# A change to a kernel

A Trainium2 kernel in raw Bass. Each change is traced through the code before it is run; then its result is given, and at the end why.

## The inputs

From the reference program:

~~~python
D_MODEL = 1024
BATCH = 1
SEQ = 1024
DEPTH = 2
ROPE_THETA = 10000.0
NORM_EPS = 1e-6
Q_BLOCK = 128
DIFF_HEADS = 4
DIFF_HEAD_DIM = 64
DIFF_QK_WIDTH = DIFF_HEADS * 2 * DIFF_HEAD_DIM
DIFF_WIDTH = DIFF_HEADS * 2 * DIFF_HEAD_DIM
DIFF_SUBLN_EPS = 1e-5
MLA_HEADS = 4
MLA_NOPE_DIM = 64
MLA_ROPE_DIM = 32
MLA_V_DIM = 64
MLA_Q_RANK = 256
MLA_KV_RANK = 128
MLA_WIDTH = MLA_HEADS * MLA_V_DIM
RET_HEADS = 4
RET_QK_DIM = 64
RET_V_DIM = 64
RET_CHUNK = 128
RET_QK_WIDTH = RET_HEADS * RET_QK_DIM
RET_WIDTH = RET_HEADS * RET_V_DIM
RET_GN_EPS = 1e-6
MIX_WIDTH = DIFF_WIDTH + MLA_WIDTH + RET_WIDTH
IN_SIZES = (DIFF_QK_WIDTH, DIFF_QK_WIDTH, DIFF_WIDTH,
            MLA_Q_RANK, MLA_KV_RANK, MLA_ROPE_DIM,
            RET_QK_WIDTH, RET_QK_WIDTH, RET_WIDTH, RET_WIDTH)
IN_COLS = sum(IN_SIZES)
FFN_HIDDEN = -(-8 * D_MODEL // (3 * 256)) * 256
kernel_name = "hybrid_diff_mla_retention_block"
_drawn_inputs = setup_inputs
def setup_inputs(seed: int = 0) -> dict:
    key = jax.random.key(seed)
    ks = jax.random.split(key, 24)
    f32 = jnp.float32
    L = DEPTH
    def dense(k, shape, fan_in):
        return jax.random.normal(k, shape, f32) * (fan_in ** -0.5)
    def gain(k, shape):
        return 1.0 + 0.01 * jax.random.normal(k, shape, f32)
    x = jax.random.normal(ks[0], (BATCH, SEQ, D_MODEL), f32)
    positions = (jnp.arange(SEQ, dtype=jnp.int32)[None, :]
                 + jax.random.randint(ks[1], (BATCH, 1), 0, 1024, dtype=jnp.int32))
    return {
        "x": x,
        "positions": positions,
        "attn_norm": gain(ks[2], (L, D_MODEL)),
        "w_in": dense(ks[3], (L, D_MODEL, IN_COLS), D_MODEL),
        "diff_lam_q1": 0.1 * jax.random.normal(ks[4], (L, DIFF_HEAD_DIM), f32),
        "diff_lam_k1": 0.1 * jax.random.normal(ks[5], (L, DIFF_HEAD_DIM), f32),
        "diff_lam_q2": 0.1 * jax.random.normal(ks[6], (L, DIFF_HEAD_DIM), f32),
        "diff_lam_k2": 0.1 * jax.random.normal(ks[7], (L, DIFF_HEAD_DIM), f32),
        "diff_subln": gain(ks[8], (L, 2 * DIFF_HEAD_DIM)),
        "mla_q_norm": gain(ks[9], (L, MLA_Q_RANK)),
        "mla_w_uq": dense(ks[10], (L, MLA_Q_RANK, MLA_HEADS * (MLA_NOPE_DIM + MLA_ROPE_DIM)), MLA_Q_RANK),
        "mla_kv_norm": gain(ks[11], (L, MLA_KV_RANK)),
        "mla_w_ukv": dense(ks[12], (L, MLA_KV_RANK, MLA_HEADS * (MLA_NOPE_DIM + MLA_V_DIM)), MLA_KV_RANK),
        "ret_gn_w": gain(ks[13], (L, RET_WIDTH)),
        "ret_gn_b": 0.01 * jax.random.normal(ks[14], (L, RET_WIDTH), f32),
        "w_out": dense(ks[15], (L, MIX_WIDTH, D_MODEL), MIX_WIDTH),
        "ffn_norm": gain(ks[16], (L, D_MODEL)),
        "w_gate": dense(ks[17], (L, D_MODEL, FFN_HIDDEN), D_MODEL),
        "w_up": dense(ks[18], (L, D_MODEL, FFN_HIDDEN), D_MODEL),
        "w_down": dense(ks[19], (L, FFN_HIDDEN, D_MODEL), FFN_HIDDEN),
        "final_norm": gain(ks[20], (D_MODEL,)),
    }
def setup_inputs(seed=0):
    import zlib
    import numpy as np
    out = dict(_drawn_inputs(seed))
    spreads = {}
    factors = {'attn_norm': 3.706,
     'diff_subln': 7.842,
     'mla_q_norm': 8.0,
     'mla_kv_norm': 8.0,
     'ret_gn_w': 8.0,
     'ret_gn_b': 8.0,
     'ffn_norm': 6.233,
     'final_norm': 5.914}
    for name, (base, spread) in spreads.items():
        noise = np.random.default_rng([zlib.crc32(name.encode()), seed]).standard_normal(out[name].shape)
        drawn = base * np.exp(spread * noise) if base else spread * noise
        out[name] = jnp.asarray(drawn.astype(out[name].dtype))
    for name, factor in factors.items():
        out[name] = (out[name] * factor).astype(out[name].dtype)
    return out
~~~

## The kernel

This version passes the check below. Parts that the changes do not touch are left out, as marked.

~~~python
import math
from contextlib import ExitStack
import numpy as np
import concourse.bass as bass
from concourse import mybir
F32 = mybir.dt.float32
F32R = mybir.dt.float32r
I32 = mybir.dt.int32
ALU = mybir.AluOpType
ACT = mybir.ActivationFunctionType
AX_X = mybir.AxisListType.X
P = 128
# ... lines 13 to 15 left out
T = SEQ // P
KD = D // P
DESC = range(T - 1, -1, -1)
DIFF_HEADS, DIFF_DIM = 4, 64
MLA_HEADS, NOPE, ROPE, MLA_V = 4, 64, 32, 64
# ... lines 21 to 27 left out
GM = GROUP // P
# ... lines 29 to 40 left out
CH_DIFF, CH_MLA, CH_UKV, CH_RET, CH_OUT, CHUNKS = 0, 4, 5, 6, 8, 10
Z_MLA, Z_RET, Z_UNITS = 4 * T, 5 * T, 7 * T
ROPE_RET = 4 * T
ATT_UNITS = DIFF_HEADS * T + MLA_HEADS * T
# ... lines 45 to 48 left out
PARTS = 4
# ... lines 50 to 54 left out
def diff_rings():
    ring, after = 2 * KD, {}
# ... lines 57 to 67 left out
PER = dict(
# ... lines 69 to 72 left out
    s_done=2 * DIFF_HEADS * T + MLA_HEADS * T, s_max=2 * DIFF_HEADS * T + MLA_HEADS * T,
    s_exp=2 * DIFF_HEADS * T + MLA_HEADS * T,
    inv_sum=ATT_UNITS, lam_ratio=DIFF_HEADS * T, p_ready=DIFF_HEADS * T, pv_done=ATT_UNITS, o_free=ATT_UNITS,
# ... lines 76 to 78 left out
    m_qrope=T,
# ... lines 80 to 112 left out
def hybrid_block_kernel(nc, x, positions, attn_norm, w_in, diff_lam_q1, diff_lam_k1, diff_lam_q2, diff_lam_k2,
# ... lines 114 to 121 left out
    KB = 1024
    HT, WSLOT, XREG, EREG, MREG, CREG = 0, 64 * KB, 128 * KB, 160 * KB, 176 * KB, 200 * KB
    def sb(name, shape, dt, at):
        return nc.alloc_sbuf_tensor_at(name, shape, dt, offset=base + at)
# ... lines 126 to 131 left out
    slots = [WSLOT, WSLOT + 32 * KB]
# ... lines 133 to 150 left out
    mv_hi = sb("mv_hi", [P, T, MLA_HEADS, MLA_V], F32R, XREG + 16 * KB)
    mv_lo = sb("mv_lo", [P, T, MLA_HEADS, MLA_V], F32R, XREG + 24 * KB)
    pt_hi = sb("pt_hi", [P, T, P], F32R, EREG)
# ... lines 154 to 159 stand in the diff
    d_mx = [sb(f"d_mx{i}", [P, P], F32, MREG + 16 * KB + 512 * i) for i in range(2)]
    square_out = sb("square_out", [P, P], F32, MREG + 17 * KB)
    m_q = sb("m_q", [P, T, MLA_HEADS, MLA_QK], F32, MREG)
    m_k = sb("m_k", [P, T, MLA_HEADS, MLA_QK], F32, MREG + 12 * KB)
# ... lines 164 to 168 left out
    mq_a = sb("mq_a", [P, MLA_HEADS, 2, 16], F32, EREG + 5120)
    mq_b = sb("mq_b", [P, MLA_HEADS, 2, 16], F32, EREG + 5632)
# ... lines 171 to 231 left out
    m_mx = [keep(f"m_mx{i}", [P, MLA_V]) for i in range(2)]
# ... lines 233 to 243 left out
    exp_sum = small(2, 2)
    inv_sum = small(2, 2)
# ... lines 246 to 263 left out
    with ctx:
        ctx.enter_context(nc.allow_non_contiguous_dma(reason="columns of gains and positions, a few KB"))
        banks = ctx.enter_context(nc.psum_tensor("banks", [P, 8, 512], F32))
        S = {name: ctx.enter_context(nc.semaphore(name)) for name in PER}
# ... lines 268 to 271 left out
        Z_BANK, O_BANK = 4, 7
        def z_bank(u):
            return O_BANK if u < T and u % 2 else Z_BANK
        TR_BANKS = (5, 6)
        NORM_BANKS = (4, 5, 6, 7)
        RET_INNER, RET_STATE, RET_OUT = (0, 1), 7, (2, 3)
        def tokens(t, n=1):
            return slice(t * P, (t + n) * P)
        def tile_of(unit):
# ... lines 281 to 287 stand in the diff
            sp.dma_start(consts[:], const_dram).then_inc(S["const_in"], 16)
            sp.dma_start(ident[:], const_dram[:, C_IDENT:C_IDENT + P]).then_inc(S["const_in"], 16)
            sp.dma_start(xz[:], const_dram[:, C_XZ:C_XZ + 8]).then_inc(S["const_in"], 16)
            sp.dma_start(cd[:], const_dram[:, C_CD:C_CD + 2]).then_inc(S["const_in"], 16)
            sp.dma_start(pos_int[:], positions.rearrange("b (t p) -> p (b t)", p=P)).then_inc(S["pos_in"], 16)
            sp.dma_start(X[:], x[0].rearrange("(t p) d -> p t d", p=P)).then_inc(S["x_in"], 16)
            const2 = const_dram[:, C_LAM:C_LAM + 2 * DEPTH].rearrange("p (l c) -> l p c", l=DEPTH)
            mixed = mixed_dram.rearrange("(t p) d -> t p d", p=P)
            with sp.Fori(0, DEPTH) as L:
                def arrives(dst, src, name):
                    sp.dma_start(dst, src).then_inc(S[name], 16)
# ... lines 299 to 311 left out
                def load_ret(p):
                    load_columns(CH_RET + p, w_ret[p][2], [COL_RET + i * RET_W + p * P for i in range(4)], P)
# ... lines 314 to 335 left out
                def store_mixed(ready, n, t, col, width, tile, unit):
                    sp.wait_ge(S[ready], L * PER[ready] + n)
                    arrives(mixed[t][:, col:col + width], tile, f"mix_out{unit % 2}")
                next_chunk(0)
                for h in range(DIFF_HEADS):
                    for t in DESC:
                        a = h * T + (T - 1 - t)
                        store_mixed("o_free", a + 1, t, h * P, P, d_mx[a % 2][:], a)
                        if t == 2 and h + 1 < DIFF_HEADS:
                            next_chunk(h + 1)
                sp.wait_ge(S["z_done"], L * PER["z_done"] + Z_MLA + T)
                load_ret(0)
                for h in range(MLA_HEADS):
# ... lines 349 to 358 stand in the diff
                sp.wait_ge(S["x_saved"], L * PER["x_saved"] + 16)
                arrives(X[:], x_dram.rearrange("(t p) d -> p t d", p=P), "x_back")
                for p in range(RET_PAIRS):
                    for t in range(T):
                        n = p * T + t
                        if t == T - 2:
                            sp.wait_ge(S["z_done"], L * PER["z_done"] + Z_RET + (p + 1) * T)
                            load_out(p)
                        store_mixed("r_mx", n + 1, t, MIX_RET + p * P, P, r_mx[n % 2][:], n)
                sp.wait_ge(S["mix_out0"], L * PER["mix_out0"] + PER["mix_out0"])
                sp.wait_ge(S["mix_out1"], L * PER["mix_out1"] + PER["mix_out1"])
                for half in range(2):
                    if half:
                        sp.wait_ge(S["tr_done"], L * PER["tr_done"] + RING - 3 * 2 * KD + 2 * KD + KD)
# ... lines 373 to 398 left out
        def _(pe):
# ... lines 400 to 403 left out
            def products(bank, pairs, first=True, last=True):
                mm = None
                for i, (lhsT, rhs) in enumerate(pairs):
                    mm = pe.matmul(bank, lhsT, rhs, start=first and i == 0, stop=last and i == len(pairs) - 1)
                return mm
            def split(a, b):
                return [(a[0], b[0]), (a[0], b[1]), (a[1], b[0])]
            with pe.Fori(0, DEPTH) as L:
                ring, freed = [0], [0]
                def ring_empty():
                    if ring[0] > freed[0]:
                        pe.wait_ge(S["tr_free"], L * PER["tr_free"] + ring[0])
                    freed[0] = ring[0]
# ... lines 417 to 430 left out
                def project(u, t, chunk, w, n, parts=(0, 1)):
# ... lines 432 to 439 left out
                    for part in parts:
                        pairs = [pair for k in range(part * KD // 2, (part + 1) * KD // 2) for pair in
# ... lines 442 to 473 left out
                def transpose_probs(tile, t):
                    for b in range(0, t + 1, 4):
                        bank = take_ring()
                        for kb in range(b, min(b + 4, t + 1)):
                            tr = pe.transpose(bank[:, tokens(kb - b)], tile[:, tokens(kb)], ident[:])
                        tr.then_inc(S["tr_done"], 1)
# ... lines 480 to 485 left out
                def diff_output(a):
# ... lines 487 to 494 left out
                    pairs = []
# ... lines 496 to 518 left out
                def mla_up(t):
# ... lines 520 to 527 left out
                    if u >= 2:
                        pe.wait_ge(S["u_free"], L * PER["u_free"] + u - 1)
                        pe.wait_ge(S["m_nope"], L * PER["m_nope"] + u - 1)
                    if u == 0:
                        pe.wait_ge(S["s_exp"], L * PER["s_exp"] + 2 * DIFF_HEADS * T)
                    ring_empty()
                    pairs = [pair for k in range(2) for pair in
                             split((ct_hi[:, k, :], ct_lo[:, k, :]), (w_uq[0][:, k, :], w_uq[1][:, k, :]))]
# ... lines 536 to 555 stand in the diff
                        products(SCORE[j % 2][:, c:c + n],
                                 split((mq_hi[:, tokens(t)], mq_lo[:, tokens(t)]), (mk_hi[:, c:c + n], mk_lo[:, c:c + n])),
# ... lines 558 to 574 stand in the diff
                    if s >= 1:
# ... lines 576 to 590 stand in the diff
                    bank = take_ring()
                    pe.transpose(bank[:, tokens(0)], r_rot[n % 2][:, 0:2, :].rearrange("p a d -> p (a d)"), ident[:])
                    pe.transpose(bank[:, tokens(1)], r_rot[n % 2][:, 2:4, :].rearrange("p a d -> p (a d)"), ident[:])
                    pe.transpose(bank[:, tokens(2)], r_xzt[n % 2][:, 0:2, :].rearrange("p a d -> p (a d)"), ident[:])\
                        .then_inc(S["tr_done"], 1)
                    ret_ready[n] = ring[0]
                ret_ready = {}
                def ret_inner(p, t):
                    n = p * T + t
                    pe.wait_ge(S["tr_free"], L * PER["tr_free"] + ret_ready[n])
                    if n >= 1:
                        pe.wait_ge(S["r_at"], L * PER["r_at"] + n)
                    hi, lo = rt_hi[n % 2], rt_lo[n % 2]
# ... lines 604 to 616 left out
                def ret_output(p, t):
# ... lines 618 to 626 left out
                    for j in range(2):
                        at_ = slice(64 * j, 64 * j + 64)
                        pairs = split((r_at_hi[:, tokens(j)], r_at_lo[:, tokens(j)]), (rv_hi[n % 3][:, at_], rv_lo[n % 3][:, at_]))
                        if t >= 1:
                            pairs += split((rt_hi[n % 2][at_, 2, :], rt_lo[n % 2][at_, 2, :]),
                                           (r_st_hi[(t - 1) % 2][at_, at_], r_st_lo[(t - 1) % 2][at_, at_]))
                        mm = products(banks[:, RET_OUT[j], 0:64], pairs)
                    mm.then_inc(S["ro_done"], 1)
                for n in range(2 * T + 2):
                    if 1 <= n <= 2 * T:
                        ret_transpose((n - 1) // T, (n - 1) % T)
                    if n >= 2:
                        ret_inner((n - 2) // T, (n - 2) % T)
# ... lines 640 to 645 stand in the diff
                pe.wait_ge(S["z_free"], L * PER["z_free"] + Z_UNITS)
                ring_empty()
                transpose_rows("mix_in", (16, 32))
                ring_empty()
                pe.wait_ge(S["r_on"], L * PER["r_on"] + 2 * T)
                for c in range(2):
                    pe.wait_ge(S["w_hi"], L * PER["w_hi"] + CH_OUT + c + 1)
                    pe.wait_ge(S["w_lo"], L * PER["w_lo"] + CH_OUT + c + 1)
                    for t in range(T):
# ... lines 655 to 657 left out
                        pairs = [pair for k in range(KD) for pair in
                                 split((ht_hi[:, k, tokens(t)], ht_lo[:, k, tokens(t)]), (w_o[c][0][:, k, :], w_o[c][1][:, k, :]))]
                        products(banks[:, q % 4, :], pairs).then_inc(S["out_done"], 1)
                transpose_rows("n_xn", (T + 4, 2 * T))
                assert ring[0] == RING
                pe.wait_ge(S["tr_free"], L * PER["tr_free"] + RING)
                pe.wait_ge(S["out_add"], L * PER["out_add"] + 2 * T)
                pe.sem_inc(S["passed"], 1)
                with pe.Fori(0, GROUPS) as g:
                    for m in range(GM):
                        pe.wait_ge(S["f_hi"], L * PER["f_hi"] + g * 3 + (m + 1))
                        pe.wait_ge(S["f_lo"], L * PER["f_lo"] + g * 3 + (m + 1))
                        for half in range(2):
# ... lines 671 to 673 left out
                            for gate_or_up in range(2):
                                pairs = []
# ... lines 676 to 683 left out
                    for t in range(T):
                        if t % 4 == 0:
                            pe.wait_ge(S["f_act"], L * PER["f_act"] + g * 4 + (3 + t // 4))
                        for c in range(2):
                            q = 2 * t + c
                            pe.wait_ge(S["d_add"], L * PER["d_add"] + g * 2 * T + (q - 3 + ADD_CREDIT))
                            pairs = [pair for m in range(GM) for pair in
# ... lines 691 to 694 left out
        def _(act):
# ... lines 696 to 702 left out
            with act.Fori(0, DEPTH) as L:
                ring = [0]
# ... lines 705 to 731 left out
                def weights(chunk, parts=range(PARTS)):
                    if chunk < CH_MLA:
                        w, n = w_diff[chunk % 2], 3 * (chunk // 2 + 1)
                    elif chunk == CH_MLA:
                        w, n = w_mla, 7
                    elif chunk == CH_UKV:
                        act.wait_ge(S["w_gain"], L * PER["w_gain"] + 1)
                        return round_weights(chunk, 16 * 10, [(w_uq[0][:], w_uq[2][:]), (w_ukv[0][:], w_ukv[2][:])], 2)
                    elif chunk < CH_OUT:
                        w, n = w_ret[chunk % 2], (11, 14)[chunk % 2]
                    else:
                        w, n = w_o[chunk % 2], (12, 15)[chunk % 2]
                    step = KD // PARTS
                    round_weights(chunk, 16 * n, [(w[0][:, i * step:(i + 1) * step, :], w[2][:, i * step:(i + 1) * step, :])
                                                  for i in parts])
                def diff_v(u):
                    if 0 <= u < DIFF_UNITS:
                        act.wait_ge(S["z_done"], L * PER["z_done"] + u + 1)
                        if u >= V_SLOTS:
                            act.wait_ge(S["pv_done"], L * PER["pv_done"] + u - V_SLOTS + 1)
                        act.activation(dv_hi[u % V_SLOTS][:], banks[:, z_bank(u), 2 * P:3 * P], ACT.Copy).then_inc(S["v_hi"], 1)
                def diff_qk(u):
                    t = tile_of(u)
                    r = round_ring()
                    bank = banks[:, TR_BANKS[r % 2], :].rearrange("p (a m n) -> p a m n", a=2, m=2)
                    act.activation(dq_hi[:, :, tokens(t)], bank[:, 0], ACT.Copy, scale=DIFF_SCALE)
                    act.activation(dk[:, :, tokens(t)], bank[:, 1], ACT.Copy).then_inc(S["tr_hi"], 1)
                def exponentials(j, dst, a, m, t):
# ... lines 760 to 772 stand in the diff
                        return
                    act.wait_ge(S["pv_done"], L * PER["pv_done"] + a + 1)
                    if a >= 1:
                        act.wait_ge(S["o_sq"], L * PER["o_sq"] + a)
                    act.activation(square_out[:], banks[:, O_BANK, 0:P], ACT.Square, scale=inv_sum[:, a % 2, 0:1],
                                   accum_out=o_ss[:, a % 2:a % 2 + 1]).then_inc(S["o_sq"], 1)
                def diff_exponentials(a):
                    if 0 <= a < DIFF_UNITS:
                        for m in range(2):
                            if a >= 2:
                                act.wait_ge(S["pv_done"], L * PER["pv_done"] + a - 1)
                            exponentials(2 * a + m, expo[a % 2][:, m, 0:(tile_of(a) + 1) * P], a, m, tile_of(a))
# ... lines 785 to 805 left out
                def mla_squares(t):
                    u = T - 1 - t
                    act.wait_ge(S["z_done"], L * PER["z_done"] + Z_MLA + u + 1)
                    if u == 0:
                        act.wait_ge(S["pv_done"], L * PER["pv_done"] + DIFF_HEADS * T)
                    else:
                        act.wait_ge(S["m_sq"], L * PER["m_sq"] + u)
                    act.activation(m_square[:], banks[:, Z_BANK, 0:Q_RANK], ACT.Square, accum_out=m_ss[:, u % 2, 0:1]).then_inc(S["m_sq2"], 1)
# ... lines 814 to 816 left out
                def mla_up(t):
                    u = T - 1 - t
                    r = round_ring()
                    if u >= 1:
                        act.wait_ge(S["u_done"], L * PER["u_done"] + u)
                    act.activation(ct_hi[:].rearrange("p b n -> p (b n)"), banks[:, TR_BANKS[r % 2], 0:3 * P], ACT.Copy).then_inc(S["tr_hi"], 1)
                    act.wait_ge(S["u_done"], L * PER["u_done"] + u + 1)
                    if u == 0:
                        act.wait_ge(S["mix_out0"], L * PER["mix_out0"] + 16 * DIFF_HEADS * T // 2)
                        act.wait_ge(S["mix_out1"], L * PER["mix_out1"] + 16 * DIFF_HEADS * T // 2)
                    qb = banks[:, 2 * (u % 2), 0:MLA_HEADS * MLA_QK].rearrange("p (h d) -> p h d", h=MLA_HEADS)
                    kvb = banks[:, 2 * (u % 2) + 1, :].rearrange("p (h d) -> p h d", h=MLA_HEADS)
# ... lines 829 to 835 stand in the diff
                    act.activation(mk_hi[:, tokens(t)], bank[:, P:2 * P], ACT.Copy).then_inc(S["tr_hi"], 1)
                for s in range(T + 1):
                    if s < T:
# ... lines 839 to 857 stand in the diff
                    if n == 0:
                        act.wait_ge(S["pv_done"], L * PER["pv_done"] + ATT_UNITS)
                    if n >= 3:
# ... lines 861 to 888 left out
                for n in range(2 * T + 2):
                    if 1 <= n <= 2 * T:
                        ret_high(n - 1)
                    if n >= 2:
# ... lines 893 to 900 stand in the diff
                    square_rows(1, t, "out_add", T + t + 1)
                high_rows(ffn_gain)
# ... lines 903 to 920 left out
        def _(dve):
# ... lines 922 to 947 left out
            with dve.Fori(0, DEPTH) as L:
                ring = [0]
# ... lines 950 to 959 left out
                def low_rows(half, gain):
                    for k in range(KD):
# ... lines 962 to 964 left out
                        hi = ht_hi[:, k, at_].bitcast(F32)
                        if gain is None:
                            lo = dve.tensor_tensor(ht_lo[:, k, at_], bank, hi, ALU.subtract)
                        else:
                            lo = dve.scalar_tensor_tensor(ht_lo[:, k, at_], bank, gain[:, k:k + 1], hi, ALU.mult, ALU.subtract)
# ... lines 970 to 1005 left out
                def diff_low(u):
# ... lines 1007 to 1012 left out
                    dve.tensor_tensor(low, bank[64:P, 1], low.bitcast(F32), ALU.subtract).then_inc(S["tr_free"], 1)
                def negated_max(j, a, m, t):
                    dve.wait_ge(S["s_done"], L * PER["s_done"] + j + 1)
                    dve.tensor_reduce(neg_max[:, a % 2, m:m + 1], SCORE[j % 2][:, 0:(t + 1) * P], AX_X, ALU.max, negate=True)\
                        .then_inc(S["s_max"], 1)
                def combine(a):
                    t = tile_of(a)
                    b = a % 2
                    dve.wait_ge(S["s_exp"], L * PER["s_exp"] + 2 * a + 2)
                    dve.reciprocal(inv_sum[:, b, :], exp_sum[:, b, :]).then_inc(S["inv_sum"], 1)
                    dve.wait_ge(S["inv_sum"], L * PER["inv_sum"] + a + 1)
                    dve.scalar_tensor_tensor(ratio[:, b:b + 1], exp_sum[:, b, 0:1], neg_lam[:], inv_sum[:, b, 1:2],
                                             ALU.mult, ALU.mult).then_inc(S["lam_ratio"], 1)
                    dve.wait_ge(S["lam_ratio"], L * PER["lam_ratio"] + a + 1)
                    e = expo[b]
# ... lines 1028 to 1039 stand in the diff
                    dve.wait_ge(S["o_rr"], L * PER["o_rr"] + a + 1)
                    if a >= 2:
                        dve.wait_ge(S[f"mix_out{a % 2}"], L * PER[f"mix_out{a % 2}"] + 16 * (a // 2))
                    dve.scalar_tensor_tensor(d_mx[a % 2][:], banks[:, O_BANK, 0:P], o_rr[:, a % 2:a % 2 + 1], subln[:],
                                             ALU.mult, ALU.mult).then_inc(S["o_free"], 1)
                def diff_maxima(a):
                    if 0 <= a < DIFF_UNITS:
                        for m in range(2):
                            negated_max(2 * a + m, a, m, tile_of(a))
# ... lines 1049 to 1064 left out
                def mla_latents(t):
# ... lines 1066 to 1074 left out
                    if u >= 1:
                        dve.wait_ge(S["tr_done"], L * PER["tr_done"] + ring[0] + 1)
# ... lines 1077 to 1079 left out
                def mla_up(t):
                    u = T - 1 - t
                    r = low_ring()
                    dve.tensor_tensor(ct_lo[:].rearrange("p b n -> p (b n)"), banks[:, TR_BANKS[r % 2], 0:3 * P],
                                      ct_hi[:].rearrange("p b n -> p (b n)").bitcast(F32), ALU.subtract).then_inc(S["tr_free"], 1)
                    dve.wait_ge(S["m_nope"], L * PER["m_nope"] + u + 1)
                    qb = banks[:, 2 * (u % 2), 0:MLA_HEADS * MLA_QK].rearrange("p (h d) -> p h d", h=MLA_HEADS)
                    kvb = banks[:, 2 * (u % 2) + 1, :].rearrange("p (h d) -> p h d", h=MLA_HEADS)
                    qr = qb[:, :, NOPE:].rearrange("p h (s d) -> p h s d", s=2)
                    if u >= 1:
                        dve.wait_ge(S["m_qrope"], L * PER["m_qrope"] + u)
                    dve.tensor_tensor(mq_a[:], qr, cos_m[:, t, :].unsqueeze(1).unsqueeze(1).to_broadcast([P, MLA_HEADS, 2, 16]), ALU.mult)
# ... lines 1092 to 1131 stand in the diff
                    bank = banks[:, Z_BANK, :]
                    if n >= 2:
                        dve.wait_ge(S["rope_sum"], L * PER["rope_sum"] + ROPE_RET + n - 1)
                    rotate(bank[:, 0:2 * P], r_ab[n % 2][0], r_ab[n % 2][1], t).then_inc(S["rope_ab"], 1)
                    dve.tensor_tensor(rv_lo[n % 3][:], bank[:, 2 * P:3 * P], rv_hi[n % 3][:].bitcast(F32), ALU.subtract)\
# ... lines 1137 to 1139 left out
                def ret_low(n):
                    r = low_ring()
                    dve.tensor_tensor(rt_lo[n % 2][:].rearrange("p b n -> p (b n)"), banks[:, TR_BANKS[r % 2], 0:3 * P],
                                      rt_hi[n % 2][:].rearrange("p b n -> p (b n)").bitcast(F32), ALU.subtract).then_inc(S["tr_free"], 1)
# ... lines 1144 to 1224 left out
        def _(pool):
# ... lines 1226 to 1229 left out
            with pool.Fori(0, DEPTH) as L:
# ... lines 1231 to 1241 left out
                def weights(chunk, parts=range(PARTS)):
                    if chunk == CH_UKV:
                        pool.wait_ge(S["w_hi"], L * PER["w_hi"] + PARTS * (chunk + 1))
                        pool.tensor_tensor(w_uq[1][:], w_uq[2][:], w_uq[0][:].bitcast(F32), ALU.subtract)
                        pool.tensor_tensor(w_ukv[1][:], w_ukv[2][:], w_ukv[0][:].bitcast(F32), ALU.subtract).then_inc(S["w_lo"], 1)
                        return
                    w = (w_diff[chunk % 2] if chunk < CH_MLA else w_mla if chunk == CH_MLA else
                         w_ret[chunk % 2] if chunk < CH_OUT else w_o[chunk % 2])
                    step = KD // PARTS
                    for i in parts:
                        pool.wait_ge(S["w_hi"], L * PER["w_hi"] + PARTS * chunk + i + 1)
                        k = slice(i * step, (i + 1) * step)
                        st = pool.tensor_tensor(w[1][:, k, :], w[2][:, k, :], w[0][:, k, :].bitcast(F32), ALU.subtract)
                        if i == PARTS - 1:
                            st.then_inc(S["w_lo"], 1)
# ... lines 1257 to 1292 left out
                def mla_roots(t):
# ... lines 1294 to 1302 left out
                    if u == 0:
                        pool.wait_ge(S["pv_done"], L * PER["pv_done"] + DIFF_HEADS * T)
                        pool.wait_ge(S["mix_out0"], L * PER["mix_out0"] + 16 * DIFF_HEADS * T // 2)
                        pool.wait_ge(S["mix_out1"], L * PER["mix_out1"] + 16 * DIFF_HEADS * T // 2)
                    pool.tensor_tensor(m_k[:, t, :, NOPE:], mk_a[:].rearrange("p s d -> p (s d)").unsqueeze(1).to_broadcast([P, MLA_HEADS, ROPE]),
                                       mk_b[:].rearrange("p s d -> p (s d)").unsqueeze(1).to_broadcast([P, MLA_HEADS, ROPE]), ALU.add)\
                        .then_inc(S["m_krope"], 1)
                def mla_q_rotation(t):
                    u = T - 1 - t
                    pool.wait_ge(S["m_qab"], L * PER["m_qab"] + u + 1)
                    pool.tensor_tensor(m_q[:, t, :, NOPE:], mq_a[:].rearrange("p h s d -> p h (s d)"), mq_b[:].rearrange("p h s d -> p h (s d)"),
                                       ALU.add).then_inc(S["m_qrope"], 1)
                for s in range(T + 1):
                    if s < T:
                        mla_roots(T - 1 - s)
# ... lines 1318 to 1324 stand in the diff
                    b = n % 2
                    if n == 0:
                        pool.wait_ge(S["pv_done"], L * PER["pv_done"] + ATT_UNITS)
# ... lines 1328 to 1332 left out
                    pool.tensor_tensor(r_xzt[b][:], r_rot[b][:], xz[:, n // T, :].unsqueeze(2).to_broadcast([P, 4, 64]), ALU.mult)\
# ... lines 1334 to 1337 left out
                def ret_inner(n):
                    pool.wait_ge(S["r_athi"], L * PER["r_athi"] + n + 1)
                    pool.tensor_tensor(r_at_lo[:], r_at[:], r_at_hi[:].bitcast(F32), ALU.subtract).then_inc(S["r_atlo"], 1)
# ... lines 1341 to 1345 left out
                def ret_norm(n):
# ... lines 1347 to 1357 left out
                    if n >= 2:
                        pool.wait_ge(S[f"mix_out{b}"], L * PER[f"mix_out{b}"] + 16 * (ATT_UNITS // 2 + n // 2))
                    pool.tensor_tensor(r_mx[b][:], r_norm[b][:], gn_w[:, cols], ALU.mult).then_inc(S["r_gw"], 1)
# ... lines 1361 to 1363 left out
                    pool.tensor_tensor(r_mx[b][:], r_mx[b][:], r_gate[n % 3][:], ALU.mult).then_inc(S["r_mx"], 1)
                ret_ring = RING - 2 * 2 * KD - 2 * T
                for n in range(2 * T + 2):
                    if n >= 2:
                        ret_inner(n - 2)
                    if n < 2 * T:
# ... lines 1370 to 1377 stand in the diff
                    for i, w in enumerate((w_gu[0], w_gu[1], w_dn)):
                        pool.wait_ge(S["f_hi"], L * PER["f_hi"] + g * 3 + (i + 1))
                        pool.tensor_tensor(w[1][:], w[2][:], w[0][:].bitcast(F32), ALU.subtract).then_inc(S["f_lo"], 1)
            for half in range(2):
                cols = slice(4 * half, 4 * half + 4)
                pool.wait_ge(S["f_sq"], 4 * half + 4)
                pool.tensor_scalar(row_ms[:, cols], row_ss[:, cols], 1.0 / D, NORM_EPS, ALU.mult, ALU.add).then_inc(S["f_ms"], 1)
# ... lines 1385 to 1408 left out
~~~

## The check

Each version is built for the chip and then run in the instruction-level simulator with its race detector on. The run must end, and the outputs must be finite and agree with the reference within bounds. A version can fail by a data race, a semaphore race, a deadlock, NaN or inf, wrong values, a read of memory that it has not written, or a refusal by the build. The simulator fills memory that was never written with NaN and refuses most reads of bytes that still belong to an earlier tile.

## Change 1, to the kernel above

~~~diff
--- before.py
+++ after.py
@@ -154,6 +154,8 @@
     pt_lo = sb("pt_lo", [P, T, P], F32R, EREG + 4 * KB)
     expo = [sb("expo0", [P, 2, SEQ], F32, EREG + 8 * KB), sb("expo1", [P, 2, SEQ], F32, MREG)]
     mexpo = [sb(f"mexpo{i}", [P, SEQ], F32, EREG + (8 + 4 * i) * KB) for i in range(2)]
+    mpt_hi = [pt_hi, sb("mpt_hi1", [P, T, P], F32R, slots[1])]
+    mpt_lo = [pt_lo, sb("mpt_lo1", [P, T, P], F32R, slots[1] + 4 * KB)]
     rope_a = [sb(f"rope_a{i}", [P, 4, 2, 32], F32, MREG + (8 + i) * KB) for i in range(2)]
     rope_b = [sb(f"rope_b{i}", [P, 4, 2, 32], F32, MREG + (10 + i) * KB) for i in range(2)]
     qk_rot = [sb(f"qk_rot{i}", [P, 4, 2, 64], F32, MREG + (12 + 2 * i) * KB) for i in range(2)]
@@ -281,7 +283,10 @@
             return T - 1 - unit % T
         DIFF_UNITS = DIFF_HEADS * T
         qk_ring = diff_rings()
-        STEPS = range(T + 2)
+        MLA_UNITS = MLA_HEADS * T
+        MLA_STEPS = range(-T, MLA_UNITS + 3)
+        def o_bank(a):
+            return (Z_BANK, O_BANK)[a % 2]
         block = ctx.enter_context(nc.Block())
         @block.sync
         def _(sp):
@@ -349,10 +354,8 @@
                     for t in DESC:
                         a = DIFF_HEADS * T + h * T + (T - 1 - t)
                         store_mixed("o_free", a + 1, t, MIX_MLA + h * MLA_V, MLA_V, m_mx[a % 2][:], a)
-                        if h == 0 and t == T - 1:
-                            sp.wait_ge(S["u_done"], L * PER["u_done"] + T)
-                            load_ret(1)
                 sp.wait_ge(S["pv_done"], L * PER["pv_done"] + ATT_UNITS)
+                load_ret(1)
                 arrives(decay[:], decay_dram.rearrange("p (a n) -> p a n", a=RET_PAIRS), "ret_in")
                 arrives(gn_w[:], ret_gn_w[L].partition_broadcast(P), "ret_in")
                 arrives(gn_b[:], ret_gn_b[L].partition_broadcast(P), "ret_in")
@@ -536,20 +539,21 @@
                     products(banks[:, 2 * (u % 2), 0:MLA_HEADS * MLA_QK], pairs)
                     products(banks[:, 2 * (u % 2) + 1, :], split((ct_hi[:, 2, :], ct_lo[:, 2, :]), (w_ukv[0][:], w_ukv[1][:])))\
                         .then_inc(S["u_done"], 1)
-                mqk_ready = {}
-                def mla_transpose(h, t):
+                def mla_transpose(u):
+                    h, t = u // T, tile_of(u)
                     if h == 0:
-                        pe.wait_ge(S["m_qrope"], L * PER["m_qrope"] + T - t)
-                        pe.wait_ge(S["m_krope"], L * PER["m_krope"] + T - t)
+                        pe.wait_ge(S["m_qrope"], L * PER["m_qrope"] + u + 1)
+                        pe.wait_ge(S["m_krope"], L * PER["m_krope"] + u + 1)
                     bank = take_ring()
                     pe.transpose(bank[0:MLA_QK, 0:P], m_q[:, t, h, :], ident[:])
                     pe.transpose(bank[0:MLA_QK, P:2 * P], m_k[:, t, h, :], ident[:]).then_inc(S["tr_done"], 1)
-                    mqk_ready[h] = ring[0]
-                def mla_scores(h, t):
-                    a = h * T + (T - 1 - t)
-                    j = 2 * DIFF_HEADS * T + a
-                    if t == T - 1:
-                        pe.wait_ge(S["tr_free"], L * PER["tr_free"] + mqk_ready[h])
+                    mqk_ring[u] = ring[0]
+                mqk_ring, mp_ring = {}, {}
+                def mla_scores(a):
+                    t = tile_of(a)
+                    j = 2 * DIFF_UNITS + a
+                    if a % T == 0:
+                        pe.wait_ge(S["tr_free"], L * PER["tr_free"] + mqk_ring[a + T - 1])
                     pe.wait_ge(S["s_exp"], L * PER["s_exp"] + j - 1)
                     for c in range(0, (t + 1) * P, 512):
                         n = min(512, (t + 1) * P - c)
@@ -558,17 +562,23 @@
                                  last=c + n != (t + 1) * P)
                     pe.matmul(SCORE[j % 2][:, tokens(t)], ident_r[:], mask_r[:], start=False, stop=True)\
                         .then_inc(S["s_done"], 1)
-                def mla_output(h, t):
-                    a = h * T + (T - 1 - t)
-                    j = 2 * DIFF_HEADS * T + a
-                    pe.wait_ge(S["s_exp"], L * PER["s_exp"] + j + 1)
-                    transpose_probs(mexpo[a % 2], t)
-                    pe.wait_ge(S["o_free"], L * PER["o_free"] + DIFF_HEADS * T + a)
-                    pe.wait_ge(S["u_free"], L * PER["u_free"] + T)
-                    ring_empty()
+                def mla_probs(a):
+                    if 0 <= a < MLA_UNITS:
+                        pe.wait_ge(S["s_exp"], L * PER["s_exp"] + 2 * DIFF_UNITS + a + 1)
+                        transpose_probs(mexpo[a % 2], tile_of(a))
+                        mp_ring[a] = ring[0]
+                def mla_output(a):
+                    if not 0 <= a < MLA_UNITS:
+                        return
+                    h, t = a // T, tile_of(a)
+                    pe.wait_ge(S["o_free"], L * PER["o_free"] + DIFF_UNITS + a - 1)
+                    if mp_ring[a] > freed[0]:
+                        pe.wait_ge(S["tr_free"], L * PER["tr_free"] + mp_ring[a])
+                        freed[0] = mp_ring[a]
+                    hi, lo = mpt_hi[a % 2], mpt_lo[a % 2]
                     pairs = [pair for kb in range(t + 1) for pair in
-                             split((pt_hi[:, kb, :], pt_lo[:, kb, :]), (mv_hi[:, kb, h, :], mv_lo[:, kb, h, :]))]
-                    products(banks[:, O_BANK, 0:MLA_V], pairs).then_inc(S["pv_done"], 1)
+                             split((hi[:, kb, :], lo[:, kb, :]), (mv_hi[:, kb, h, :], mv_lo[:, kb, h, :]))]
+                    products(banks[:, o_bank(a), 0:MLA_V], pairs).then_inc(S["pv_done"], 1)
                 for s in range(T + 1):
                     if s < T:
                         mla_latents(T - 1 - s)
@@ -576,15 +586,15 @@
                         mla_up(T - s)
                 pe.wait_ge(S["u_free"], L * PER["u_free"] + T)
                 pe.wait_ge(S["m_nope"], L * PER["m_nope"] + T)
-                for h in range(-1, MLA_HEADS):
-                    for s in STEPS:
-                        t = T - 1 - s
-                        if h >= 0 and s < T:
-                            mla_scores(h, t)
-                        if h + 1 < MLA_HEADS and 1 <= s <= T:
-                            mla_transpose(h + 1, t + 1)
-                        if h >= 0 and 1 <= s <= T:
-                            mla_output(h, t + 1)
+                for a in MLA_STEPS:
+                    if 0 <= a < MLA_UNITS and a % T:
+                        mla_scores(a)
+                    mla_probs(a - 1)
+                    if a + T < MLA_UNITS:
+                        mla_transpose(a + T)
+                    mla_output(a - 2)
+                    if 0 <= a < MLA_UNITS and a % T == 0:
+                        mla_scores(a)
                 def ret_transpose(p, t):
                     n = p * T + t
                     pe.wait_ge(S["r_xz"], L * PER["r_xz"] + n + 1)
@@ -640,6 +650,7 @@
                     if n < 2 * T:
                         if n == 0:
                             pe.wait_ge(S["s_exp"], L * PER["s_exp"] + PER["s_exp"])
+                            pe.wait_ge(S["o_free"], L * PER["o_free"] + PER["o_free"])
                         project(Z_RET + n, n % T, CH_RET + n // T, w_ret[n // T], 512)
                     if n >= 2:
                         ret_output((n - 2) // T, (n - 2) % T)
@@ -760,13 +771,13 @@
                     act.wait_ge(S["s_max"], L * PER["s_max"] + j + 1)
                     act.activation(dst, SCORE[j % 2][:, 0:(t + 1) * P], ACT.Exp, bias=neg_max[:, a % 2, m:m + 1],
                                    accum_out=exp_sum[:, a % 2, m:m + 1]).then_inc(S["s_exp"], 1)
-                def high_probs(a, t):
+                def high_probs(a, t, hi=pt_hi, behind=0):
                     for b in range(0, t + 1, 4):
                         r = round_ring()
                         n = min(4, t + 1 - b)
                         if a >= 1:
-                            act.wait_ge(S["pv_done"], L * PER["pv_done"] + a)
-                        act.activation(pt_hi[:, b:b + n, :], banks[:, TR_BANKS[r % 2], 0:n * P].rearrange("p (b n) -> p b n", n=P),
+                            act.wait_ge(S["pv_done"], L * PER["pv_done"] + a - behind)
+                        act.activation(hi[:, b:b + n, :], banks[:, TR_BANKS[r % 2], 0:n * P].rearrange("p (b n) -> p b n", n=P),
                                        ACT.Copy).then_inc(S["tr_hi"], 1)
                 def diff_square(a):
                     if not 0 <= a < DIFF_UNITS:
@@ -829,7 +840,8 @@
                     act.activation(mv_hi[:, t], kvb[:, :, NOPE:], ACT.Copy).then_inc(S["m_vhi"], 1)
                     act.activation(m_q[:, t, :, 0:NOPE], qb[:, :, 0:NOPE], ACT.Copy)
                     act.activation(m_k[:, t, :, 0:NOPE], kvb[:, :, 0:NOPE], ACT.Copy).then_inc(S["m_nope"], 1)
-                def mla_qk(h, t):
+                def mla_qk(u):
+                    t = tile_of(u)
                     r = round_ring()
                     bank = banks[0:MLA_QK, TR_BANKS[r % 2], :]
                     act.activation(mq_hi[:, tokens(t)], bank[:, 0:P], ACT.Copy, scale=MLA_SCALE)
@@ -839,19 +851,15 @@
                         mla_squares(T - 1 - s)
                     if s >= 1:
                         mla_up(T - s)
-                for h in range(-1, MLA_HEADS):
-                    for s in STEPS:
-                        t = T - 1 - s
-                        a = DIFF_HEADS * T + h * T + s
-                        if h >= 0 and s < T:
-                            act.wait_ge(S["pv_done"], L * PER["pv_done"] + a - 1)
-                            exponentials(2 * DIFF_HEADS * T + h * T + s, mexpo[a % 2][:, 0:(t + 1) * P], a, 0, t)
-                        if h + 1 < MLA_HEADS and 1 <= s <= T:
-                            mla_qk(h + 1, t + 1)
-                        if h >= 0 and 1 <= s <= T:
-                            high_probs(a - 1, t + 1)
-                        if h in (0, 1) and s == 4:
-                            weights(CH_RET + h)
+                for a in MLA_STEPS:
+                    if 0 <= a - 1 < MLA_UNITS:
+                        high_probs(DIFF_UNITS + a - 1, tile_of(a - 1), mpt_hi[(a - 1) % 2], 1)
+                    if 0 <= a < MLA_UNITS:
+                        exponentials(2 * DIFF_UNITS + a, mexpo[a % 2][:, 0:(tile_of(a) + 1) * P], a, 0, tile_of(a))
+                    if a + T < MLA_UNITS:
+                        mla_qk(a + T)
+                    if T <= a < T + PARTS:
+                        weights(CH_RET, [a - T])
                 def ret_gate_and_v(n):
                     act.wait_ge(S["z_done"], L * PER["z_done"] + Z_RET + n + 1)
                     bank = banks[:, Z_BANK, :]
@@ -893,8 +901,10 @@
                         ret_inner(n - 2)
                     if n < 2 * T:
                         ret_gate_and_v(n)
-                    if n == T + 1:
-                        weights(CH_OUT)
+                    if 2 <= n < 2 + PARTS:
+                        weights(CH_RET + 1, [n - 2])
+                    if T + 2 <= n < T + 2 + PARTS:
+                        weights(CH_OUT, [n - T - 2])
                 weights(CH_OUT + 1)
                 high_rows(None)
                 for t in range(T):
@@ -1028,12 +1038,12 @@
                     n = (t + 1) * P
                     dve.scalar_tensor_tensor(e[:, 0, 0:n], e[:, 1, 0:n], ratio[:, b:b + 1], e[:, 0, 0:n], ALU.mult, ALU.add)\
                         .then_inc(S["p_ready"], 1)
-                def low_probs(t):
+                def low_probs(t, hi=pt_hi, lo=pt_lo):
                     for b in range(0, t + 1, 4):
                         r = low_ring()
                         n = min(4, t + 1 - b)
-                        dve.tensor_tensor(pt_lo[:, b:b + n, :], banks[:, TR_BANKS[r % 2], 0:n * P].rearrange("p (b n) -> p b n", n=P),
-                                          pt_hi[:, b:b + n, :].bitcast(F32), ALU.subtract).then_inc(S["tr_free"], 1)
+                        dve.tensor_tensor(lo[:, b:b + n, :], banks[:, TR_BANKS[r % 2], 0:n * P].rearrange("p (b n) -> p b n", n=P),
+                                          hi[:, b:b + n, :].bitcast(F32), ALU.subtract).then_inc(S["tr_free"], 1)
                 def diff_finish(a):
                     if not 0 <= a < DIFF_UNITS:
                         return
@@ -1092,40 +1102,44 @@
                     dve.tensor_tensor(mq_b[:], qr[:, :, ::-1, :], sin_m[:, t].unsqueeze(1).to_broadcast([P, MLA_HEADS, 2, 16]),
                                       ALU.mult).then_inc(S["m_qab"], 1)
                     dve.tensor_tensor(mv_lo[:, t], kvb[:, :, NOPE:], mv_hi[:, t].bitcast(F32), ALU.subtract).then_inc(S["u_free"], 1)
-                def mla_low(h, t):
+                def mla_low(u):
+                    t = tile_of(u)
                     r = low_ring()
                     bank = banks[0:MLA_QK, TR_BANKS[r % 2], :]
                     dve.scalar_tensor_tensor(mq_lo[:, tokens(t)], bank[:, 0:P], MLA_SCALE, mq_hi[:, tokens(t)].bitcast(F32),
                                              ALU.mult, ALU.subtract)
                     dve.tensor_tensor(mk_lo[:, tokens(t)], bank[:, P:2 * P], mk_hi[:, tokens(t)].bitcast(F32), ALU.subtract)\
                         .then_inc(S["tr_free"], 1)
+                def mla_sum(a):
+                    if 0 <= a < MLA_UNITS:
+                        dve.wait_ge(S["s_exp"], L * PER["s_exp"] + 2 * DIFF_UNITS + a + 1)
+                        dve.reciprocal(inv_sum[:, a % 2, 0:1], exp_sum[:, a % 2, 0:1]).then_inc(S["inv_sum"], 1)
                 def mla_finish(a):
+                    if not 0 <= a < MLA_UNITS:
+                        return
+                    a += DIFF_UNITS
                     b = a % 2
                     dve.wait_ge(S["pv_done"], L * PER["pv_done"] + a + 1)
                     dve.wait_ge(S["inv_sum"], L * PER["inv_sum"] + a + 1)
-                    n = a
-                    dve.wait_ge(S[f"mix_out{a % 2}"], L * PER[f"mix_out{a % 2}"] + 16 * (n // 2))
-                    dve.tensor_scalar(m_mx[b][:], banks[:, O_BANK, 0:MLA_V], inv_sum[:, b, 0:1], None, ALU.mult)\
+                    dve.wait_ge(S[f"mix_out{b}"], L * PER[f"mix_out{b}"] + 16 * (a // 2))
+                    dve.tensor_scalar(m_mx[b][:], banks[:, o_bank(a), 0:MLA_V], inv_sum[:, b, 0:1], None, ALU.mult)\
                         .then_inc(S["o_free"], 1)
                 for s in range(T + 1):
                     if s < T:
                         mla_latents(T - 1 - s)
                     if s >= 1:
                         mla_up(T - s)
-                for h in range(-1, MLA_HEADS):
-                    for s in STEPS:
-                        t = T - 1 - s
-                        a = DIFF_HEADS * T + h * T + s
-                        if h >= 0 and s < T:
-                            j = 2 * DIFF_HEADS * T + h * T + s
-                            negated_max(j, a, 0, t)
-                        if h + 1 < MLA_HEADS and 1 <= s <= T:
-                            mla_low(h + 1, t + 1)
-                        if h >= 0 and 1 <= s <= T:
-                            low_probs(t + 1)
-                            dve.wait_ge(S["s_exp"], L * PER["s_exp"] + 2 * DIFF_HEADS * T + h * T + s)
-                            dve.reciprocal(inv_sum[:, (a - 1) % 2, 0:1], exp_sum[:, (a - 1) % 2, 0:1]).then_inc(S["inv_sum"], 1)
-                            mla_finish(a - 1)
+                for a in MLA_STEPS:
+                    if 0 <= a < MLA_UNITS and a % T:
+                        negated_max(2 * DIFF_UNITS + a, a, 0, tile_of(a))
+                    if 0 <= a - 1 < MLA_UNITS:
+                        low_probs(tile_of(a - 1), mpt_hi[(a - 1) % 2], mpt_lo[(a - 1) % 2])
+                    if a + T < MLA_UNITS:
+                        mla_low(a + T)
+                    if 0 <= a < MLA_UNITS and a % T == 0:
+                        negated_max(2 * DIFF_UNITS + a, a, 0, tile_of(a))
+                    mla_finish(a - 3)
+                    mla_sum(a - 1)
                 def ret_rotate(n):
                     t = n % T
                     dve.wait_ge(S["v_hi"], L * PER["v_hi"] + ROPE_RET + n + 1)
@@ -1318,7 +1332,6 @@
                     if s >= 1:
                         mla_q_rotation(T - s)
                 weights(CH_RET)
-                weights(CH_RET + 1)
                 def rs_count(n):
                     return n - n // T
                 def ret_scaled(n):
@@ -1370,8 +1383,10 @@
                         ret_scaled(n)
                     if n >= 2:
                         ret_norm(n - 2)
-                    if n == T + 1:
-                        weights(CH_OUT)
+                    if 2 <= n < 2 + PARTS:
+                        weights(CH_RET + 1, [n - 2])
+                    if T + 2 <= n < T + 2 + PARTS:
+                        weights(CH_OUT, [n - T - 2])
                 weights(CH_OUT + 1)
                 inverse_roots(1)
                 with pool.Fori(0, GROUPS) as g:
~~~

### Trace

**Step 1. Hunks in order.**
- Allocations: `mpt_hi`/`mpt_lo` become pairs. The second members take 8 KiB at `slots[1]`.
- `STEPS` goes. `MLA_STEPS = range(-T, MLA_UNITS + 3)` is -8..34. `o_bank(a)` alternates banks 4 and 7.
- SP: `load_ret(1)` moves behind `pv_done` of `ATT_UNITS`.
- PE: transpose, scores, probabilities and output are indexed by flat unit. Output lags scores by two and uses `o_bank`. `scores` at `a % T == 0` goes last in its step.
- PE: an `o_free` wait is added before the first retention `project`.
- ACT: `high_probs` takes a buffer and `behind`. The MLA loop is flat and the `pv_done` wait before `exponentials` is removed. `weights(CH_RET)` is split in parts.
- ACT retention loop: `CH_RET + 1` and `CH_OUT` are split in parts.
- DVE: `low_probs` takes buffers, `mla_sum` is split from `mla_finish`, and the MLA loop is flat with a reordered `negated_max`.
- Pool: `weights(CH_RET + 1)` moves into the retention loop and `CH_OUT` is split.

**Step 2. The bytes at `slots[1]`.** Does anything live there while `mpt_hi[1]` is written? The first write is ACT's `high_probs(33, ...)` at a = 2. ACT's `mla_up` has already waited `u_done` up to 8, so PE's reads of chunk 5's weights are over, wherever in the slot those sit. The next owner would be chunk `CH_RET + 1`, whose `load_ret(1)` is now behind `pv_done` of 64, when every probability buffer has been read. This closes.

**Step 3. Reuse of `mpt`.** `high_probs(A, ..., behind=1)` waits `pv_done >= A - 1`, and the buffer's previous reader is unit A-2. For A = 34 that is 33, which is unit 32 done. For A = 32 the buffer is the old `pt_hi`, last read by diff unit 31, and the wait is only 31. However, ACT's `mla_squares` at u == 0 already waited `pv_done` of 32. This closes.

**Step 4. Output banks.** `mla_output(0)` writes bank 4, which held the latents. PE waits `u_free` of T before the loop, and DVE's latent reads precede that in its order. `mla_output(1)` writes bank 7 with `o_free >= 32`, so diff unit 31 is finished. `mla_output(2)` waits 33, so unit 0's bank 4 has been read. The retention `project` into bank 4 has the new wait `o_free >= 64`. In `mla_finish`, `a += DIFF_UNITS` adds 32, so parity is kept. This closes.

**Step 5. `mexpo` without its `pv_done` wait.** `exponentials(a)` overwrites the buffer of a-2. ACT has just run `high_probs(a-1)`, which works on transposes of a-1 issued after those of a-2. The tensor engine page of the Trainium skill states that matmuls start and complete in program order, and a transpose is one. Settled.

**Step 6. Ring order.** Per step PE issues probs(a-1) then transpose(a+T). ACT does `high_probs(a-1)` then `mla_qk(a+T)`. DVE does `low_probs(a-1)` then `mla_low(a+T)`. The three sequences agree entry by entry, and the total is unchanged.

**Step 7. Overwriting `mq_hi`/`mk_hi` at a head boundary.** At a = 8 PE issues `mla_transpose(16)` before `mla_scores(8)`. Both concern tile 7. Does `mla_qk(16)` destroy head 1's tile 7 before scores(8) reads it? ACT's order in the step is:

`exponentials(2 * DIFF_UNITS + a, ...)`, then `mla_qk(a + T)`.

The exponentials wait `s_max`, which follows `s_done` of unit 8. So ACT rounds the new tile only after the scores are read. The overwrite is prevented, but only by making `mla_qk(a+T)` depend on `negated_max(a)`. That dependence needs checking against DVE's order.

**Step 8. Step a = 0, all three engines.** Negative steps first: at a = -8 PE transposes u = 0, ACT runs `mla_qk(0)`, DVE runs `mla_low(0)`, and so on to u = 7 at a = -1. No scores are involved, so these drain.

At a = 0:
- PE: `a % T` is 0, so the first `mla_scores` is skipped. `mla_probs(-1)` is empty. `mla_transpose(8)` is issued. `mla_output(-2)` is empty. Then `mla_scores(0)` waits `tr_free` of `mqk_ring[7]`, which is met, and j = 64 waits `s_exp >= 63`, also met. `s_done` reaches 65.
- ACT: `high_probs` is skipped (a-1 = -1). Then `exponentials(64, ...)` executes `act.wait_ge(S["s_max"], L * PER["s_max"] + j + 1)`, that is 65. `s_max` stands at 64 from the diff units. ACT blocks here. `mla_qk(8)` comes behind it.
- DVE: `if 0 <= a < MLA_UNITS and a % T` is false. `low_probs` is skipped. Next is `if a + T < MLA_UNITS: mla_low(a + T)`, that is `mla_low(8)`, and only after it `negated_max(64, 0, 0, 7)`, the sole source of the 65th `s_max`.

`mla_low(8)` calls `low_ring()` and reads `mq_hi[:, tokens(7)]` and `mk_hi[:, tokens(7)]`, which `mla_qk(8)` writes with `.then_inc(S["tr_hi"], 1)`.

**Step 9. Does `low_ring` really wait?** Its body is left out. Every use subtracts the high part just written by ACT under `tr_hi`, and in `low_probs`, `diff_low` and `mla_up` no other printed wait orders that read. So the wait on `tr_hi` for this ring entry must be inside it. `tr_hi` rises once per entry, in ACT order, and the entry for unit 8 is exactly the one ACT has not reached. No earlier count can stand in for it.

The cycle is then: DVE in `mla_low(8)` waits for ACT's `mla_qk(8)`; ACT waits in `exponentials(64)` for `s_max` 65; DVE would give that only after `mla_low(8)`. Both are in-order queues, ScalarE and VectorE being strict FIFO by the tensor engine page. Neither moves.

The deleted loop had `negated_max` before `mla_low` on DVE and exponentials before `mla_qk` on ACT, which matched. The new DVE order for `a % T == 0` no longer matches ACT's. At other steps, a = 1 for example, `negated_max(65)` comes first and agrees.

**Step 10. Remaining places.** `exp_sum[a % 2]` is rewritten by `exponentials(a)` after `s_max` of a, and DVE's `mla_sum(a-2)` sits before `negated_max(a)`, so it is ordered. `inv_sum[a % 2]` is rewritten by `mla_sum(a-1)` right after `mla_finish(a-3)` read it. That is a write after a read on one in-order engine, with lower weight. `CH_RET + 1` parts at n = 2..5 follow `load_ret(1)`, and Pool takes them in ACT's order, so no cycle shows there.

**Step 11. Weighing.** The cycle at a = 0 of the first layer involves no timing: it holds on every schedule, and comes before any doubtful access in the later steps. Were the `tr_hi` wait absent, the same place would be a race, but that reading is unlikely. The forecast is a hang in the first MLA score step, with DVE on `tr_hi` and ACT on `s_max`.

Verdict before the run: it deadlocks (chance of passing: 4 in 100).

### Result

The version deadlocked.

~~~text
DeadlockException: Deadlock detected!
simulate(): machine quiescent with 10 timeline(s) still parked — deadlock:
  Core 0: DVE waits for ACT, ACT waits for DVE.
  The program has branches, so an instruction said to be still to come may never run.
  Core 0: DVE is stuck at I-11816 (TensorScalarPtr, kernel.py:1109): tr_hi (Sem116) is 112 and must be >= 113. ACT I-7588 (Activation, kernel.py:734) adds 1 on each pass of its loop, and ACT is stuck in that loop at I-9004; 231 more instructions would add to it.
  Core 0: ACT is stuck at I-9004 (Activation, kernel.py:772): s_max (Sem124) is 64 and must be >= 65. DVE I-10439 (TensorReduce, kernel.py:1026) adds 1 on each pass of its loop, and DVE is stuck in that loop at I-11816; 95 more instructions would add to it.
  Core 0: SP is stuck at I-517 (DMACopy, kernel.py:303): o_free (Sem130) is 32 and must be >= 33. DVE I-10499 (TensorScalarPtr, kernel.py:1053) adds 1 on each pass of its loop, and DVE is stuck in that loop at I-11816; 63 more instructions would add to it.
  Core 0: PL is stuck at I-14264 (TensorTensor, kernel.py:1268): w_hi (Sem108) is 24 and must be >= 25. ACT I-76
~~~

## Trying a fix

Steps 8 and 9 found this cycle: DVE's `tr_hi` 113 is `mla_low(8)`'s wait for ACT's `mla_qk(8)`, and ACT's `s_max` 65 is `exponentials(64, ...)`'s wait for the `negated_max` placed behind `mla_low(8)`. The same order would also block steps a = 8 and 16.

~~~diff
--- before.py
+++ after.py
@@ -1135,8 +1135,8 @@
                     if 0 <= a - 1 < MLA_UNITS:
                         low_probs(tile_of(a - 1), mpt_hi[(a - 1) % 2], mpt_lo[(a - 1) % 2])
+                    if 0 <= a < MLA_UNITS and a % T == 0:
+                        negated_max(2 * DIFF_UNITS + a, a, 0, tile_of(a))
                     if a + T < MLA_UNITS:
                         mla_low(a + T)
-                    if 0 <= a < MLA_UNITS and a % T == 0:
-                        negated_max(2 * DIFF_UNITS + a, a, 0, tile_of(a))
                     mla_finish(a - 3)
                     mla_sum(a - 1)
~~~

DVE now takes `low_probs(a - 1)`, `negated_max(a)`, `mla_low(a + T)` at a head boundary, as ACT does. PE reaches `mla_scores(a)` after one probability entry and one transpose, which likely need only entries DVE has already freed. The maximum also keeps `mq_lo` and `mk_lo` intact until the scores have read them. Ring counts stay. The main risk is a later fault that the hang hid, in left-out slot layouts or the retention loop. Chance of passing: 80 in 100.

The patched version failed with a data race.

~~~text
RaceCondition: Single-core race (core 0)
WRITE(stats_208) without proper synchronization with prior op READ(stats_208) which is DVE instruction #545, but this WRITE is only synchronized with DVE instructions through #541.
Prior Instruction I-11884 : DVE TensorScalarPtr wait:S[mix_out0]>=R[DVE_tmp_11881] out=[dt.float32@m_mx0_209_set:[[64, 128], [1, 64]]] in=[dt.float32@banks_set+2048:[[4096, 128], [1, 64]], dt.float32@stats_208_set+68:[[144, 128], [1, 1]]] op0=AluOpType.mult reverse0=False op1=AluOpType.bypass reverse1=False apply_transpose=False is_tensor_scalar_addr=False is_scalar_tensor_tensor=False is_tensor_tensor_scan=False negate_second_output=False  update:S[o_free]++1
Current Instruction I-11886 : DVE Reciprocal wait:S[s_exp]>=R[DVE_tmp_11841] out=[dt.float32@stats_208_set+68:[[144, 128], [1, 1]]] in=[dt.float32@stats_208_set+64:[[144, 128], [1, 1]]]  update:S[inv_sum]++1
~~~

### A second try, on top of the first

The first cycle is gone, and the data race it hid shows. Prior I-11884 is `mla_finish(0)` at step a = 3: it reads `inv_sum[:, 0, 0:1]` and raises `o_free`. Current I-11886 is the reciprocal of `mla_sum(2)`, which rewrites that column right behind it. Its `s_exp` wait orders only through DVE instruction #541, while the reader is #545, so one queue's order does not count here. Step 10 passed this overwrite. The change set it off by running `mla_sum(a - 1)` straight after `mla_finish(a - 3)`. `mla_sum(a)` must know that unit a - 2 is finished, which is `o_free` at `DIFF_UNITS + a - 1`: 33 for a = 2. A wait there keeps both the two slots and the new lag. The other reuses in the DVE loop already have a wait between.

~~~diff
--- before.py
+++ after.py
@@ -1114,4 +1114,5 @@
                     if 0 <= a < MLA_UNITS:
                         dve.wait_ge(S["s_exp"], L * PER["s_exp"] + 2 * DIFF_UNITS + a + 1)
+                        dve.wait_ge(S["o_free"], L * PER["o_free"] + DIFF_UNITS + a - 1)
                         dve.reciprocal(inv_sum[:, a % 2, 0:1], exp_sum[:, a % 2, 0:1]).then_inc(S["inv_sum"], 1)
                 def mla_finish(a):
~~~

The wait covers every `mla_finish` up to unit a - 2, all of them ahead in the same DVE queue, so it cannot close a cycle. For a = 0 and 1 it asks 31 and 32, which the diff units have supplied. No count or byte changes. What is left is a further fault in the later MLA steps or the retention loop, where the `slots[1]` reuse and the split weights rest partly on left-out lines. Chance of passing: 83 in 100.

The patched version passed the check.

The run confirms that both hunks together pass, not that the wait would pass alone; nothing was run on a chip. This cures the cycle and the reported race. It gives up rounding DVE's next tile ahead of the maximum at a head boundary, and any overlap of `mla_sum(a)` with `mla_finish(a - 2)`. More `inv_sum` slots would need a less recent `o_free` count. The first try's claim that PE likely needs only ring entries already freed rests on `take_ring`, whose body is left out. The second try credits the reach through DVE instruction #541 to the `s_exp` wait; the message gives it only as the reach of the write's ordering and does not say which wait supplied it.

## Why change 1 failed

Two in-order engines must not each hold the other's increment behind their own wait. The rule comes from the code and message. Before the change, DVE took `negated_max` before `mla_low` in every step. The Trainium skill's tensor engine page calls ScalarE and VectorE strict FIFO, so a chip would hang too (not run).

The race has its own rule, shown by the second message: on DVE the checker does not count an overwrite as ordered behind a read on the same engine by queue order; it takes a wait that reaches that read, directly or by way of other engines, or an explicit drain; the `s_exp` wait stood there and did not reach it. Before the change, `mla_finish(a - 1)` followed its own reciprocal, and the next reciprocal on that slot came after further DVE waits on the other engines.

The trace in hindsight. The forecast of a hang was right, and step 8 decided it. Step 9 inferred the `tr_hi` wait inside the left-out `low_ring`; the message confirms it. Step 2's later owners of `slots[1]` also rest on left-out lines.

Step 10 misnames a slot: at step a, `mla_sum(a-1)` and `mla_finish(a-3)` both touch `inv_sum` at index (a - 1) % 2, not a % 2. It gave that overwrite lower weight, as one on an in-order engine. Once the cycle was gone the checker refused it, and the patched version, which waits for `o_free` there, passed. Whether a chip would get the overwrite wrong is not settled by these runs.

To carry over. When a change reorders calls on two in-order engines that wait on each other, write both orders side by side for every kind of step, the special cases (here `a % T == 0`) included, and check that no increment stands behind the wait that needs it. When a change moves a write close behind a read of the same bytes on one engine, look for the wait that orders them.
